# A change to a kernel

A Trainium2 kernel in Tile. Each change is traced through the code before it is run; then its result is given, and at the end why.

## The inputs

From the reference program:

~~~python
D_MODEL = 1024
BATCH = 1
SEQ = 2048
DEPTH = 1
N_MIXERS = 2
EPS = 1e-6
GLA_HEADS = 4
GLA_DK = D_MODEL // 2 // GLA_HEADS
GLA_DV = D_MODEL // GLA_HEADS
GLA_GATE_RANK = 16
GLA_GATE_TAU = 16.0
GLA_CHUNK = 64
GLA_IN = 2 * GLA_HEADS * GLA_DK + GLA_HEADS * GLA_DV + GLA_GATE_RANK + GLA_HEADS * GLA_DV
MLA_HEADS = 8
MLA_NOPE = 128
MLA_ROPE = 64
MLA_V = D_MODEL // MLA_HEADS
MLA_Q_LORA = D_MODEL // 4
MLA_KV_LORA = D_MODEL // 8
MLA_IN = MLA_Q_LORA + MLA_KV_LORA + MLA_ROPE
MLA_SCALE = (MLA_NOPE + MLA_ROPE) ** -0.5
ROPE_THETA = 10000.0
Q_BLOCK = 128
MOE_GROUPS = 8
MOE_PER_GROUP = 8
MOE_EXPERTS = MOE_GROUPS * MOE_PER_GROUP
MOE_TOPK = 2
MOE_FF = D_MODEL // 4
MOE_BLOCK = 128
kernel_name = 'hybrid_gla_mla_hier_moe'
_drawn_inputs = setup_inputs
def setup_inputs(seed: int = 0) -> dict:
    key = jax.random.key(seed)
    ks = jax.random.split(key, 24)
    f32 = jnp.float32
    n_gla = (DEPTH + N_MIXERS - 1) // N_MIXERS
    n_mla = DEPTH // N_MIXERS
    def nrm(k, shape, fan_in):
        return jax.random.normal(k, shape, f32) * (fan_in ** -0.5)
    def gain(k, shape):
        return 1.0 + 0.1 * jax.random.normal(k, shape, f32)
    x = jax.random.normal(ks[0], (BATCH, SEQ, D_MODEL), f32)
    offsets = jax.random.randint(ks[1], (BATCH, 1), 0, 4096, dtype=jnp.int32)
    positions = offsets + jnp.arange(SEQ, dtype=jnp.int32)[None, :]
    return {
        'x': x,
        'positions': positions,
        'attn_norm': gain(ks[2], (DEPTH, D_MODEL)),
        'ffn_norm': gain(ks[3], (DEPTH, D_MODEL)),
        'final_norm': gain(ks[4], (D_MODEL,)),
        'gla_w_in': nrm(ks[5], (n_gla, D_MODEL, GLA_IN), D_MODEL),
        'gla_w_gate': nrm(ks[6], (n_gla, GLA_GATE_RANK, GLA_HEADS * GLA_DK), GLA_GATE_RANK),
        'gla_b_gate': 0.1 * jax.random.normal(ks[7], (n_gla, GLA_HEADS * GLA_DK), f32),
        'gla_out_norm': gain(ks[8], (n_gla, GLA_DV)),
        'gla_w_o': nrm(ks[9], (n_gla, GLA_HEADS * GLA_DV, D_MODEL), GLA_HEADS * GLA_DV),
        'mla_w_in': nrm(ks[10], (n_mla, D_MODEL, MLA_IN), D_MODEL),
        'mla_q_norm': gain(ks[11], (n_mla, MLA_Q_LORA)),
        'mla_w_uq': nrm(ks[12], (n_mla, MLA_Q_LORA, MLA_HEADS, MLA_NOPE + MLA_ROPE), MLA_Q_LORA),
        'mla_kv_norm': gain(ks[13], (n_mla, MLA_KV_LORA)),
        'mla_w_uk': nrm(ks[14], (n_mla, MLA_KV_LORA, MLA_HEADS, MLA_NOPE), MLA_KV_LORA),
        'mla_w_uv': nrm(ks[15], (n_mla, MLA_KV_LORA, MLA_HEADS, MLA_V), MLA_KV_LORA),
        'mla_w_o': nrm(ks[16], (n_mla, MLA_HEADS * MLA_V, D_MODEL), MLA_HEADS * MLA_V),
        'moe_w_group': nrm(ks[17], (DEPTH, D_MODEL, MOE_GROUPS), D_MODEL),
        'moe_w_expert': nrm(ks[18], (DEPTH, D_MODEL, MOE_EXPERTS), D_MODEL),
        'moe_w1': nrm(ks[19], (DEPTH, MOE_EXPERTS, D_MODEL, MOE_FF), D_MODEL),
        'moe_w3': nrm(ks[20], (DEPTH, MOE_EXPERTS, D_MODEL, MOE_FF), D_MODEL),
        'moe_w2': nrm(ks[21], (DEPTH, MOE_EXPERTS, MOE_FF, D_MODEL), MOE_FF),
    }
def setup_inputs(seed=0):
    import zlib
    import numpy as np
    out = dict(_drawn_inputs(seed))
    spreads = {}
    factors = {}
    for name, (base, spread) in spreads.items():
        noise = np.random.default_rng([zlib.crc32(name.encode()), seed]).standard_normal(out[name].shape)
        drawn = base * np.exp(spread * noise) if base else spread * noise
        out[name] = __import__('jax').numpy.asarray(drawn.astype(out[name].dtype))
    for name, factor in factors.items():
        out[name] = (out[name] * factor).astype(out[name].dtype)
    return out
~~~

## The kernel

This version passes the check below. Parts that the changes do not touch are left out, as marked.

~~~python
from collections import deque
from contextlib import ExitStack
import numpy as np
import concourse.bass as bass
import concourse.tile as tile
from concourse import mybir
from concourse._compat import with_exitstack
from concourse.masks import make_identity
F32 = mybir.dt.float32
F32R = mybir.dt.float32r
BF16 = mybir.dt.bfloat16
I32 = mybir.dt.int32
U32 = mybir.dt.uint32
AF = mybir.ActivationFunctionType
OP = mybir.AluOpType
PSUM = bass.MemoryType.PSUM
DRAM = bass.MemoryType.DRAM
S = 2048
D = 1024
NT = S // 128
NK = D // 128
H = 4
DK = 128
DV = 256
RANK = 16
TAU = 16.0
EPS = 1e-6
CH = 64
MID = 32
BLK = 512
NB = S // BLK
E = 64
FF = 256
GR = 8
BIG = 1.0e30
NBIG = 30
NA = 96 + RANK
WARM = 14
W2 = 2 * D
WIDE = (9, 10)
PAIRS = 8
XBS = 3
YS = 3
MERGE = 3
CAP = 96
ROWS = CAP // 16
MORE = 128
SLOTS = CAP + MORE * ((S + 12 - CAP + MORE - 1) // MORE)
NSENT = 4 * S
ORDER = [i % GR * (E // GR) + i // GR for i in range(E)]
NTAIL = 29
LN_EXP = "natural_log_exp_and_others"
def split(nc, hi, lo, src, scale=None, eng=None):
    eng = eng or nc.vector
    if scale is None:
        nc.scalar.activation(hi, src, AF.Copy)
        eng.tensor_tensor(lo, src, hi.bitcast(F32), op=OP.subtract)
    else:
        nc.scalar.activation(hi, src, AF.Copy, scale=scale)
        eng.scalar_tensor_tensor(lo, src, scale, hi.bitcast(F32), op0=OP.mult, op1=OP.subtract)
def mm3(nc, out, x, w, start, stop):
    nc.tensor.matmul(out, x[0], w[0], start=start, stop=False)
    nc.tensor.matmul(out, x[0], w[1], start=False, stop=False)
    nc.tensor.matmul(out, x[1], w[0], start=False, stop=stop)
def rsqrt_mean(nc, pool, ssq, n, width, tag):
    v = pool.tile([128, width], F32, name=tag + "v")
    nc.vector.tensor_scalar(v, ssq, 1.0 / n, EPS, op0=OP.mult, op1=OP.add)
    y = pool.tile([128, width], F32, name=tag + "y")
    nc.scalar.activation(y, v, AF.Ln)
    nc.scalar.activation(y, y, AF.Exp, scale=-0.5)
    t = pool.tile([128, width], F32, name=tag + "t")
    nc.vector.tensor_tensor(t, y, y, op=OP.mult)
    nc.vector.tensor_tensor(t, t, v, op=OP.mult)
    nc.vector.tensor_scalar(t, t, -0.5, 1.5, op0=OP.mult, op1=OP.add)
    nc.vector.tensor_tensor(y, y, t, op=OP.mult)
    return y
def big_tile(big, dtype=F32R):
    return big.tile([128, D], dtype, name="big")
class Slots:
    def __init__(self):
        self.pools, self.owner = [], {}
    def add(self, pool, n):
        self.pools.append([pool, n])
    def tile(self, dtype=F32R):
        for p in self.pools:
            if p[1]:
                p[1] -= 1
                t = big_tile(p[0], dtype)
                self.owner[id(t)] = (p, t)
                return t
        raise AssertionError("no slot is free")
    def free(self, *tiles):
        for t in tiles:
            self.owner.pop(id(t))[0][1] += 1
    def room(self):
        return sum(p[1] for p in self.pools)
def phase_gla(tc, c, a, s, big, ep):
    nc = tc.nc
    with ExitStack() as ctx:
        one = ctx.enter_context(tc.tile_pool(name="g_one", bufs=1, side="right", reuse_waits="tile"))
        wk = ctx.enter_context(tc.tile_pool(name="g_wk", bufs=1, side="right", reuse_waits="tile"))
        vp = ctx.enter_context(tc.tile_pool(name="g_vp", bufs=6, side="right", reuse_waits="tile"))
        sm = ctx.enter_context(tc.tile_pool(name="g_sm", bufs=2, side="right", reuse_waits="tile"))
        ps = ctx.enter_context(tc.tile_pool(name="g_ps", bufs=1, space=PSUM, reuse_waits="tile"))
        ident = c["ident"]
        warm = ps.tile([128, BLK], F32, name="misc", bufs=2)
        for _ in range(11):
            nc.tensor.matmul(warm[:, 0:128], c["ones"], c["ones"], start=True, stop=True)
        g_attn = one.tile([128, NK], F32, name="g_attn")
        nc.scalar.dma_start(g_attn, a["attn_norm"].rearrange("(k p) -> p k", p=128), allow_slow_non_contiguous=True)
        WQ, WV, HT, halves = {}, {}, {}, {}
        def raw_wqk(h, j):
            r = big_tile(big, F32)
            nc.sync.dma_start(r, a["w_qk"][h, :, j * D:(j + 1) * D])
            return r
        def raw_wvr(h, j):
            r = big_tile(big, F32)
            nc.sync.dma_start(r, a["w_vr"][h, :, j * D:(j + 1) * D])
            return r
        def split_w(raw, first, width, store, h, parts=None, eng=None):
            if (h, first, width) not in halves:
                halves[h, first, width] = big_tile(big), big_tile(big)
            hi, lo = halves[h, first, width]
            for i in parts or range(D // width):
                sl = slice(i * width, (i + 1) * width)
                split(nc, hi[:, sl], lo[:, sl], raw[:, sl], g_attn[:, first + i:first + i + 1], eng)
                store[h, first + i] = (hi[:, sl], lo[:, sl])
        def raw_x(b, j):
            r = big_tile(big, F32)
            nc.sync.dma_start(r, a["xT"][b, :, j * D:(j + 1) * D])
            return r
        def split_x(b, j, raw, eng=None):
            hi, lo = big_tile(big), big_tile(big)
            split(nc, hi, lo, raw, eng=eng)
            HT[0, b, j] = (hi, lo)
        def store_x(b, j):
            hi, lo = HT[0, b, j]
            nc.sync.dma_start(s["hT"][b, j, 0], hi.bitcast(F32))
            nc.sync.dma_start(s["hT"][b, j, 1], lo.bitcast(F32))
        def load_x(h, b, j):
            hi, lo = big_tile(big), big_tile(big)
            nc.sync.dma_start(hi.bitcast(F32), s["hT"][b, j, 0])
            nc.sync.dma_start(lo.bitcast(F32), s["hT"][b, j, 1])
            HT[h, b, j] = (hi, lo)
        rx = {}
        def pieces(src, n):
            r = big_tile(big, F32)
            w = D // n
            return r, [lambda i=i: nc.sync.dma_start(r[:, i * w:(i + 1) * w], src[:, i * w:(i + 1) * w]) for i in range(n)]
        def split_half(b, j, raw, i):
            if i == 0:
                HT[0, b, j] = big_tile(big), big_tile(big)
            hi, lo = HT[0, b, j]
            sl = slice(i * BLK, (i + 1) * BLK)
            split(nc, hi[:, sl], lo[:, sl], raw[:, sl])
# ... lines 156 to 167 left out
        onorm = one.tile([128, 2], F32, name="onorm")
# ... lines 169 to 177 left out
        wg = one.tile([128, H * DK], F32R, name="wg")
        aT = one.tile([128, S], F32R, name="aT")
        nc.gpsimd.memset(aT.bitcast(F32), 1.0)
        wa = one.tile([128, NK, NA], F32R, name="wa")
        nc.gpsimd.memset(wa.bitcast(F32), 0.0)
        reset = one.tile([128, BLK], F32, name="reset")
        nc.gpsimd.memset(reset, 1.0)
        nc.gpsimd.memset(reset.rearrange("p (c i) -> p c i", i=CH)[:, :, 0:1], 0.0)
        upto = one.tile([128, 128], I32, name="upto")
        diff = one.tile([128, 128], F32, name="diff")
        nc.gpsimd.iota(diff, pattern=[[1, 128]], base=0, channel_multiplier=-1, allow_small_or_imprecise_dtypes=True)
        ATs = []
        for i in range(2):
            t = one.tile([128, 128], F32, name=f"AT{i}")
# ... lines 192 to 207 left out
        table = [LN_EXP]
        def ln_exp():
            if table[0] != LN_EXP:
                nc.scalar.preload_act_table_set(LN_EXP)
                table[0] = LN_EXP
        rs2 = one.tile([128, NT], F32, name="rs2")
        rsh = one.tile([128, NT], F32, name="rsh")
        DG = {}
        XS = {}
        def load_stats(b, t):
            XS[b, t] = sm.tile([128, D], F32, name="xs") if b else big_tile(big, F32)
            nc.sync.dma_start(XS[b, t], a["x"][b * BLK + t * 128:b * BLK + (t + 1) * 128, :])
        def square(b, t):
            if t == 0:
                XS[b] = sm.tile([128, 4], F32, name="xssq")
            if b == 0 and t > 1:
                nc.vector.scalar_tensor_tensor(XS[b, t], XS[b, t], 1.0, XS[b, t], op0=OP.mult, op1=OP.mult,
                                               accum_out=XS[b][:, t:t + 1])
            else:
                nc.scalar.activation(XS[b, t], XS[b, t], AF.Square, accum_out=XS[b][:, t:t + 1])
        def stats(b):
            ssq = XS[b]
            ln_exp()
            r = rsqrt_mean(nc, sm, ssq, D, 4, "xr")
            sl = slice(4 * b, 4 * b + 4)
            nc.vector.tensor_tensor(rs2[:, sl], r, r, op=OP.mult)
            nc.vector.tensor_scalar(rsh[:, sl], r, 0.5, None, op0=OP.mult)
            DG[b] = one.tile([128, 4, 128], F32, name="dg")
            for t in range(4):
                nc.vector.tensor_scalar(DG[b][:, t, :], ident, r[:, t:t + 1], None, op0=OP.mult)
        PA = {}
        def proj_a(b):
            proj_a_mm(b)
            proj_a_out(b)
        def proj_a_mm(b):
            dg = DG[b]
            p = ps.tile([128, BLK], F32, name="misc", bufs=2)
            for k in range(NK):
                hi, lo = xk(0, b, k)
                nc.tensor.matmul(p[0:NA, :], wa[:, k, :], hi, start=(k == 0), stop=False)
                nc.tensor.matmul(p[0:NA, :], wa[:, k, :], lo, start=False, stop=(k == NK - 1))
            bc = ps.tile([128, BLK], F32, name="misc", bufs=2)
            for t in range(4):
                nc.tensor.matmul(bc[:, t * 128:(t + 1) * 128], c["ones"], dg[:, t, :], start=True, stop=True)
            PA[b] = p, bc
        def proj_a_out(b):
            p, bc = PA[b]
            blk = slice(b * BLK, (b + 1) * BLK)
            r = DG[b].rearrange("p t i -> p (t i)")
            nc.scalar.activation(r, bc, AF.Copy)
            nc.vector.tensor_tensor(p[0:NA, :], p[0:NA, :], r[0:NA], op=OP.mult)
            nc.scalar.activation(aT[0:NA, blk], p[0:NA, :], AF.Copy)
            lo = slice(64, 64 + RANK)
            nc.vector.tensor_tensor(aT[lo, blk], p[lo, :], aT[lo, blk].bitcast(F32), op=OP.subtract)
        def xk(h, b, k):
            hi, lo = HT[h, b, k // 2]
            sl = slice(k % 2 * BLK, (k % 2 + 1) * BLK)
            return hi[:, sl], lo[:, sl]
        Q, K, V, GT, G = {}, {}, {}, {}, {}
        def proj_qk(n, which, k0=0, k1=NK):
            h, b = divmod(n, NB)
            if k0 == 0:
                for w in which:
                    (Q, K)[w][n] = ps.tile([128, BLK], F32, name="pq" if w == 0 else "pk")
            for k in range(k0, k1):
                for w in which:
                    o = slice(w * DK, (w + 1) * DK)
                    hi, lo = WQ[h, k]
                    mm3(nc, (Q, K)[w][n], (hi[:, o], lo[:, o]), xk(h, b, k), k == 0, k == NK - 1)
        PV = {}
        def proj_vr(n, t, k0=0, k1=NK, tag="pvr"):
            h, b = divmod(n, NB)
            if k0 == 0:
                PV[n, t] = ps.tile([128, 512], F32, name=tag, bufs=2)
            sl = slice(t * 128, (t + 1) * 128)
            for k in range(k0, k1):
                hi, lo = xk(h, b, k)
                mm3(nc, PV[n, t], (hi[:, sl], lo[:, sl]), WV[h, k], k == 0, k == NK - 1)
        def proj_vr_out(n, t):
            h, b = divmod(n, NB)
            p = PV[n, t]
            col = slice(4 * b + t, 4 * b + t + 1)
            v = vp.tile([128, 2, DV], F32R, name="v")
            split(nc, v[:, 0, :], v[:, 1, :], p[:, :DV], rs2[:, col])
            V[n, t] = v
            g = vp.tile([128, DV], F32, name="gt")
            nc.scalar.activation(g, p[:, DV:], AF.Tanh, scale=rsh[:, col])
            table[0] = None
            nc.vector.scalar_tensor_tensor(g, g, 1.0, p[:, DV:], op0=OP.add, op1=OP.mult)
            GT[n, t] = g
        NC = BLK // CH
        NP = BLK // 128
        def gates(n):
            h, b = divmod(n, NB)
            z = ps.tile([128, BLK], F32, name="misc", bufs=2)
            nc.tensor.matmul(z, wg[:, h * DK:(h + 1) * DK], aT[:, b * BLK:(b + 1) * BLK], start=True, stop=True)
            t = wk.tile([128, BLK], F32, name="gt_t")
# ... lines 305 to 309 left out
            g = wk.tile([128, BLK], F32, name="gt_g")
            nc.vector.tensor_tensor_scan(g, reset, t, 0.0, OP.mult, OP.add)
            G[n] = (t, g)
        def decays(n):
# ... lines 314 to 316 left out
            qA = wk.tile([128, BLK], F32, name="qA")
            kA = wk.tile([128, BLK], F32, name="kA")
            eI = wk.tile([128, BLK], F32, name="eI")
            eS = wk.tile([128, BLK], F32, name="eS")
            dec = sm.tile([128, NC], F32, name="dec")
            dec2 = sm.tile([128, NP], F32, name="dec2")
# ... lines 323 to 332 left out
        def products(n):
            qA, kA, eI, eS, decp, dec2 = G[n]
            qX = wk.tile([128, NP, 3, CH], F32, name="qX")
            kX = wk.tile([128, NP, 3, CH], F32, name="kX")
            qI = wk.tile([128, 2, NP, 128], F32R, name="qI")
# ... lines 338 to 351 left out
        KS, AT, ST, OG, SSQ = {}, {}, {}, {}, {}
        def chunk1(n, p):
            qA, kA, qX, kX, qI, dec2 = G[n]
            m = ps.tile([128, BLK], F32, name="misc", bufs=2)
# ... lines 356 to 359 left out
            ks = sm.tile([128, 2, 128], F32R, name="ks")
# ... lines 361 to 364 left out
            at = sm.tile([128, 2, 128], F32R, name="at")
            split(nc, at[:, 0, :], at[:, 1, :], f)
            AT[n, p] = at
        def chunk2(n, p):
# ... lines 369 to 373 left out
            pd = ps.tile([128, DV], F32, name="pd")
            mm3(nc, pd, (ks[:, 0, :], ks[:, 1, :]), v2, True, True)
            po = ps.tile([128, DV], F32, name="po")
# ... lines 377 to 380 left out
            st = sm.tile([128, DV], F32, name="st")
# ... lines 382 to 385 left out
            sp = sm.tile([128, 2, DV], F32R, name="sp")
            split(nc, sp[:, 0, :], sp[:, 1, :], st)
            ST[h] = (st, sp)
            if p == 0:
                SSQ[n] = sm.tile([128, 4], F32, name="ossq")
            og = vp.tile([128, DV], F32, name="og", bufs=8)
# ... lines 392 to 394 left out
        def epi_a(n):
            b = n % NB
            sl = slice(4 * b, 4 * b + 4)
            w = sm.tile([128, 4], F32, name="orw")
            nc.vector.tensor_tensor(w, SSQ[n], rs2[:, sl], op=OP.mult)
            ln_exp()
            r = rsqrt_mean(nc, sm, w, DV, 4, "or")
            nc.vector.scalar_tensor_tensor(w, r, 0.5, rs2[:, sl], op0=OP.mult, op1=OP.mult)
            for p in range(4):
                nc.vector.tensor_scalar(OG[n, p], OG[n, p], w[:, p:p + 1], None, op0=OP.mult)
        def epi_b(n):
            h, b = divmod(n, NB)
            hi, lo = big_tile(big), big_tile(big)
            for half in range(2):
                m = ps.tile([128, BLK], F32, name="misc", bufs=2)
                for p in range(4):
                    nc.tensor.transpose(m[:, p * 128:(p + 1) * 128], OG[n, p][:, half * 128:(half + 1) * 128], ident)
                v = lambda x: x.rearrange("q (p f i) -> q p f i", p=4, f=2)[:, :, half, :]
                split(nc, v(hi), v(lo), m.rearrange("q (p i) -> q p i", i=128), onorm[:, half:half + 1])
            for i, x in enumerate((hi, lo)):
                nc.sync.dma_start(s["oT"][4 * b:4 * b + 4, i, :, h * DV:(h + 1) * DV].rearrange("t q f -> q t f"),
                                  x.bitcast(F32).rearrange("q (t f) -> q t f", f=DV))
        def init_table():
            t = big_tile(big, I32)
            v = t.rearrange("p (n w) -> p n w", w=2)
            nc.gpsimd.memset(v[:, :, 0:1], NSENT)
            nc.gpsimd.memset(v[:, :, 1:2], 0)
            left, at = SLOTS * E // 128, 0
            while left:
                n = min(left, D // 2)
                nc.sync.dma_start(s["table"][at:at + 128 * n].rearrange("(p n) w -> p n w", p=128), v[:, 0:n, :])
                left, at = left - n, at + 128 * n
        N = H * NB
        todo = deque()
        def step():
            if todo:
                for f, *args in todo.popleft():
                    f(*args)
        def push(n):
            todo.append([(chunk1, n, 0)])
            for p in range(3):
                todo.append([(chunk2, n, p), (chunk1, n, p + 1)])
            todo.append([(chunk2, n, 3)])
        pool = nc.gpsimd
        def raws(b, js):
            rx.update({(b, j): raw_x(b, j) for j in js})
        def steps(k):
            for _ in range(k):
                step()
# ... lines 444 to 695 left out
        pm = {0: [ps.tile([128, 512], F32, name=t) for t in ("pq", "pk")],
              1: [ps.tile([128, 512], F32, name="pvr", bufs=2) for _ in range(2)]}
# ... lines 698 to 715 left out
class OutProj:
    def __init__(self, tc, a, s, slots):
        self.nc, self.a, self.s, self.slots = tc.nc, a, s, slots
        self.raw, self.w, self.o, self.x1 = {}, {}, {}, {}
    def raw_wo(self, ks):
        for k in ks:
            self.raw[k] = self.slots.tile(F32)
            self.nc.sync.dma_start(self.raw[k], self.a["w_o"][k * 128:(k + 1) * 128, :])
    def split_wo(self, ks, eng=None):
        for k in ks:
            self.w[k] = self.slots.tile(), self.slots.tile()
            split(self.nc, *self.w[k], self.raw[k], eng=eng)
            self.slots.free(self.raw[k])
    def load_o(self, t):
        self.o[t] = self.slots.tile(), self.slots.tile()
        for i, x in enumerate(self.o[t]):
            self.nc.sync.dma_start(x.bitcast(F32), self.s["oT"][t, i])
    def load_x(self, t):
        self.x1[t] = self.slots.tile(F32)
        self.nc.sync.dma_start(self.x1[t], self.a["x"][t * 128:(t + 1) * 128, :])
    def mm(self, pm, t, k0, k1):
        hi, lo = self.o[t]
        for k in range(k0, k1):
            sl = slice(k * 128, (k + 1) * 128)
            whi, wlo = self.w[k]
            for xo, w in ((hi, whi), (hi, wlo), (lo, whi)):
                for i in range(2):
                    self.nc.tensor.matmul(pm[i], xo[:, sl], w[:, i * 512:(i + 1) * 512],
                                          start=(k == 0 and w is whi and xo is hi), stop=(k == NK - 1 and xo is lo))
            if t == NT - 1:
# ... lines 746 to 748 left out
    def add(self, pm, t):
        for i in range(2):
            sl = slice(i * 512, (i + 1) * 512)
            self.nc.vector.tensor_tensor(self.x1[t][:, sl], pm[i], self.x1[t][:, sl], op=OP.add)
def phase_out(tc, c, a, s, slots, ep, ex, one):
    nc = tc.nc
    with ExitStack() as ctx:
        sm = ctx.enter_context(tc.tile_pool(name="r_sm", bufs=2, side="right", reuse_waits="tile"))
        ps = ctx.enter_context(tc.tile_pool(name="r_ps", bufs=1, space=PSUM, reuse_waits="tile"))
        ident = c["ident"]
        wr = one.tile([128, NK, GR + E], F32, name="wr")
        nc.scalar.dma_start(wr, a["w_router"].rearrange("(k p) r -> p k r", p=128))
        gcol = one.tile([128, NK], F32, name="gcol")
        nc.scalar.dma_start(gcol, a["ffn_norm"].rearrange("(k p) -> p k", p=128), allow_slow_non_contiguous=True)
        gff = slots.tile(F32)
        nc.sync.dma_start(gff, bass.AP(tensor=a["ffn_norm"].tensor, offset=a["ffn_norm"].offset, ap=[[0, 128], [1, D]]))
        iota = one.tile([128, 128], F32, name="iota")
        nc.gpsimd.iota(iota, pattern=[[1, 128]], base=0, channel_multiplier=0, allow_small_or_imprecise_dtypes=True)
        slot = one.tile([128, CAP], F32, name="slot")
        nc.gpsimd.iota(slot.rearrange("p (a b) -> p a b", b=ROWS), pattern=[[1, 16], [16, ROWS]], base=0, channel_multiplier=0,
                       allow_small_or_imprecise_dtypes=True)
        diff = one.tile([128, 128], F32, name="rdiff")
        nc.gpsimd.iota(diff, pattern=[[1, 128]], base=0, channel_multiplier=-1, allow_small_or_imprecise_dtypes=True)
        before = one.tile([128, 128], BF16, name="before")
        nc.gpsimd.tensor_scalar(before, diff, 0.0, None, op0=OP.is_gt)
        ones = one.tile([128, 128], BF16, name="onesb")
        nc.gpsimd.memset(ones, 1.0)
        seen = one.tile([128, E], BF16, name="seen")
        nc.gpsimd.memset(seen, 0.0)
        first = one.tile([1, E], F32, name="first")
        nc.gpsimd.iota(first.rearrange("p (a b c) -> p a b c", a=GR // 4, b=4), pattern=[[0, GR // 4], [4, 4], [0, E // GR]], base=0,
                       channel_multiplier=0, allow_small_or_imprecise_dtypes=True)
        nc.gpsimd.tensor_copy(seen[0:1, :], first)
        ent = one.tile([128, NT, 2, 2], I32, name="ent")
        nc.gpsimd.iota(ent[:, :, :, 0], pattern=[[128, NT], [0, 2]], base=0, channel_multiplier=1)
        spacer = one.tile([1, 1], F32, name="spacer")
        scat = []
        nc.scalar.preload_act_table_set(LN_EXP)
        PM, X, LG, HT, R = {}, {}, {}, {}, {}
        def out_proj(t, k0, k1):
            if k0 == 0:
                PM[t] = [ps.tile([128, 512], F32, name=f"pm{i}", bufs=2) for i in range(2)]
            ep.mm(PM[t], t, k0, k1)
        def add(t):
            if t in PM:
                ep.add(PM[t], t)
        def stat(t):
            h = slots.tile(F32)
            ssq = sm.tile([128, 1], F32, name="ssq")
            nc.scalar.activation(h, ep.x1[t], AF.Square, accum_out=ssq)
            X[t] = (h, rsqrt_mean(nc, sm, ssq, D, 1, "r"))
        def store(t):
            nc.sync.dma_start(s["X"][t * 128:(t + 1) * 128, :], ep.x1[t])
        def finish(t):
            add(t)
            stat(t)
            store(t)
        def norm(t):
            h, r = X[t]
            nc.vector.scalar_tensor_tensor(h, ep.x1[t], r, gff, op0=OP.mult, op1=OP.mult)
            nc.sync.dma_start(s["h"][t * 128:(t + 1) * 128, :], h)
            slots.free(h, ep.x1[t])
        def transpose(t):
            hT = slots.tile(F32)
            for i in range(2):
                p = ps.tile([128, 512], F32, name="ptr", bufs=2)
                for k in range(4):
                    kk = 4 * i + k
                    nc.tensor.transpose(p[:, k * 128:(k + 1) * 128], ep.x1[t][:, kk * 128:(kk + 1) * 128], ident)
                nc.scalar.activation(hT[:, i * 512:(i + 1) * 512], p, AF.Copy)
            HT[t] = hT
        def logits(t):
            pl = ps.tile([128, 2 * E], F32, name="pl")[:, 0:GR + E]
            for k in range(NK):
                nc.tensor.matmul(pl, HT[t][:, k * 128:(k + 1) * 128], wr[:, k, :], start=(k == 0), stop=(k == NK - 1))
            LG[t] = sm.tile([128, GR + E], F32, name="lg")
            nc.vector.tensor_scalar(LG[t], pl, X[t][1], None, op0=OP.mult)
            slots.free(HT[t])
        def choose(t):
            lg = LG[t]
            mx = sm.tile([128, 2, 8], F32, name="mx")
            gi = sm.tile([128, 8], U32, name="gi")
            nc.vector.max(mx[:, 0, :], lg[:, 0:GR])
            nc.vector.max_index(gi, mx[:, 0, :], lg[:, 0:GR])
            gif = sm.tile([128, 1], F32, name="gif")
            nc.vector.tensor_copy(gif, gi[:, 0:1])
            pen = sm.tile([128, GR], F32, name="pen")
            nc.vector.tensor_scalar(pen, iota[:, :GR], gif, None, op0=OP.is_equal)
            nc.vector.tensor_scalar(pen, pen, 2 * BIG, -BIG, op0=OP.mult, op1=OP.add)
            le = sm.tile([128, E], F32, name="le")
            nc.vector.tensor_tensor(le.rearrange("p (g e) -> p g e", g=GR),
                                    lg[:, GR:].rearrange("p (g e) -> p g e", g=GR),
                                    pen[:, :, None].to_broadcast([128, GR, E // GR]), op=OP.min)
            ei = sm.tile([128, 8], U32, name="ei")
            nc.vector.max(mx[:, 1, :], le)
            neg = sm.tile([128, 2], F32, name="neg")
            nc.vector.tensor_scalar(neg, mx[:, :, 0], -1.0, None, op0=OP.mult)
            nc.vector.max_index(ei, mx[:, 1, :], le)
            ef = sm.tile([128, 2], F32, name="ef")
            nc.vector.tensor_copy(ef, ei[:, 0:2])
            oh = sm.tile([128, 2, E], BF16, name="oh")
            for i in range(2):
                nc.vector.tensor_scalar(oh[:, i, :], iota[:, :E], ef[:, i:i + 1], None, op0=OP.is_equal)
            m = sm.tile([128, E], BF16, name="m")
            nc.vector.tensor_tensor(m, oh[:, 0, :], oh[:, 1, :], op=OP.add)
            R[t] = (m, oh, ef, mx, neg)
        def weigh(t):
            mx, neg = R[t][3:]
            lg = LG[t]
            ex = sm.tile([128, 2, 8], F32, name="ex")
            sums = sm.tile([128, 2], F32, name="sums")
            nc.scalar.activation(ex[:, 0, :], lg[:, 0:GR], AF.Exp, bias=neg[:, 0:1], accum_out=sums[:, 0:1])
            nc.scalar.activation(ex[:, 1, :], mx[:, 1, :], AF.Exp, bias=neg[:, 1:2], accum_out=sums[:, 1:2])
            rc = sm.tile([128, 3], F32, name="rc")
            nc.vector.reciprocal(rc[:, 0:2], sums)
            p = sm.tile([128, 3], F32, name="p")
            nc.vector.tensor_scalar(p[:, 0:2], ex[:, 1, 0:2], rc[:, 1:2], None, op0=OP.mult)
            nc.vector.tensor_tensor(p[:, 2:3], p[:, 0:1], p[:, 1:2], op=OP.add)
            nc.vector.reciprocal(rc[:, 2:3], p[:, 2:3])
            nc.vector.tensor_scalar(ent[:, t, :, 1].bitcast(F32), p[:, 0:2], rc[:, 2:3], rc[:, 0:1], op0=OP.mult, op1=OP.mult)
        def place(t):
            address(t, rank(t))
            put(t)
        def rank(t):
            m, oh = R[t][:2]
            pr = ps.tile([128, 2 * E], F32, name="prk")[:, 0:E]
            nc.tensor.matmul(pr, before, m, start=True, stop=False)
            nc.tensor.matmul(pr, ones, seen, start=False, stop=True)
            pos = sm.tile([128, 2], F32, name="pos")
            pj = sm.tile([128, E], F32, name="pj")
            for i in range(2):
                nc.vector.scalar_tensor_tensor(pj, pr, 1.0, oh[:, i, :], op0=OP.mult, op1=OP.mult,
                                               accum_out=pos[:, i:i + 1])
            return pos
        ADDR = {}
        def address(t, pos):
            m, ef = R[t][0], R[t][2]
            ADDR[t] = one.tile([128, 2], I32, name=f"addr{t}") if t >= NT - MERGE else sm.tile([128, 2], I32, name="addr")
            nc.vector.scalar_tensor_tensor(ADDR[t], pos, float(E), ef, op0=OP.mult, op1=OP.add)
            nc.vector.tensor_tensor(seen, seen, m, op=OP.add)
        def put(t):
            addr = ADDR[t]
            for i in range(2):
                nc.gpsimd.memset(spacer, 0.0)
                st = nc.gpsimd.indirect_dma_start(
                    out=s["table"], out_offset=bass.IndirectOffsetOnAxis(ap=addr[:, i:i + 1], axis=0),
                    in_=ent[:, t, i, :], in_offset=None)
                for o in scat:
                    tc.declare_no_dep(st.ins, o.ins, reason="every slot is written once")
                scat.append(st)
        MG = {}
        def part(t, pos):
            oh = R[t][1]
            both = slots.tile(F32)
            rhs = both[:, 0:4 * E].rearrange("p (i w e) -> p i w e", i=2, w=2)
            at = both[:, 4 * E:4 * E + 2 * CAP].rearrange("p (i c) -> p i c", i=2)
            for i in range(2):
                nc.vector.tensor_scalar(at[:, i, :], slot, pos[:, i:i + 1], None, op0=OP.is_equal)
                for w, v in enumerate((gone[:, t - NT + MERGE:t - NT + MERGE + 1], ent[:, t, i, 1:2].bitcast(F32))):
                    nc.scalar.activation(rhs[:, i, w, :], oh[:, i, :], AF.Copy, scale=v)
            MG[t] = both, at, rhs
        def merge(p, ts):
            for t in ts:
                both, at, rhs = MG[t]
                for i in range(2):
                    nc.tensor.matmul(p[0:CAP], at[:, i, :], rhs[:, i].rearrange("p w e -> p (w e)"),
                                     start=(t == NT - MERGE and i == 0), stop=(t == NT - 1 and i == 1))
                slots.free(both)
        def merged(p, early):
            nc.vector.tensor_tensor(s["tok"], p[0:CAP, 0:E], early[:, :, 0], op=OP.add)
            nc.vector.tensor_tensor(s["gate"], p[0:CAP, E:], early[:, :, 1].bitcast(F32), op=OP.add)
        s["tok"] = one.tile([CAP, E], I32, name="tok")
        s["gate"] = one.tile([CAP, E], F32, name="gate")
        gone = one.tile([128, MERGE], F32, name="gone")
        nc.gpsimd.iota(gone, pattern=[[128, MERGE]], base=S - 128 * MERGE - NSENT, channel_multiplier=1, allow_small_or_imprecise_dtypes=True)
        for t in (2, 3):
            ep.load_o(t)
            ep.load_x(t)
        L = NT - 1
        early = one.tile([CAP, E, 2], I32, name="early")
        nc.vector.tensor_tensor(wr, wr, gcol[:, :, None].to_broadcast([128, NK, GR + E]), op=OP.mult)
        for t in range(2):
            finish(t)
# ... lines 932 to 964 left out
        for b in range(ROWS):
            nc.sync.dma_start(early[b:CAP:ROWS], s["table"].rearrange("(p e) w -> p e w", e=E)[16 * b:16 * (b + 1)])
# ... lines 967 to 972 left out
        hs = slots.tile(F32)
# ... lines 974 to 976 left out
        logits(L)
        nc.scalar.activation(hs, hs, AF.Copy, scale=X[L][1])
        last = ps.tile([128, 2 * E], F32, name="pl")
        address(L - 1, pos)
        nc.sync.dma_start(s["h"][L * 128:(L + 1) * 128, :], hs)
        store(L)
        slots.free(hs, ep.x1[L])
# ... lines 984 to 988 left out
        merge(last, (L,))
        merged(last, early)
        address(L, pos)
        pc = ps.tile([128, 2 * E], F32, name="pl")[:, 0:E]
        nc.tensor.matmul(pc, ones, seen, start=True, stop=True)
        nc.vector.tensor_copy(s["counts"], pc)
        def rest():
            for t in range(NT - MERGE, NT):
                put(t)
        return rest
class Experts:
    def __init__(self, tc, a):
        self.nc, self.a = tc.nc, a
        self.slots, self.n = deque(), 0
        self.raw, self.w = {}, {}
        order = []
        for e in range(E + 1):
            order += [(e, 0), (e, 1), (e - 1, 2)]
        self.order = [x for x in order if 0 <= x[0] < E]
        self.fetched = self.done = 0
    def add(self, pool, n):
        self.slots.extend([pool] * n)
        self.n += n
    def tile(self, dtype):
        p = self.slots.popleft()
        return p.tile([128, W2], dtype, name="wide"), p
    def fetch(self, most):
        while self.fetched < len(self.order) and self.fetched - self.done < most:
            e, j = self.order[self.fetched]
            self.fetched += 1
            self.raw[e, j] = self.tile(F32)
            self.nc.sync.dma_start(self.raw[e, j][0], self.a["w_moe"][ORDER[e], j])
    def split(self, e, j, late=None):
        r, p = self.raw.pop((e, j))
        (hi, ph), (lo, pl) = self.tile(F32R), self.tile(F32R)
        self.nc.scalar.activation(hi, r, AF.Copy)
        if late:
            late()
        self.nc.vector.tensor_tensor(lo, r, hi.bitcast(F32), op=OP.subtract)
        self.done += 1
        self.slots.append(p)
        self.w[e, j] = hi, lo, (ph, pl)
    def use(self, e, j):
        hi, lo, pools = self.w.pop((e, j))
        self.slots.extend(pools)
        return hi, lo
def phase_moe(tc, c, a, s, ex, plan, rest):
    nc = tc.nc
    with ExitStack() as ctx:
        wk = ctx.enter_context(tc.tile_pool(name="m_wk", bufs=2, side="right", reuse_waits="tile"))
        ps = ctx.enter_context(tc.tile_pool(name="m_ps", bufs=1, space=PSUM, reuse_waits="tile"))
        left = ctx.enter_context(tc.tile_pool(name="wide_l", bufs=WIDE[1], side="left", reuse_waits="tile"))
        xp = ctx.enter_context(tc.tile_pool(name="m_x", bufs=1, side="left", reuse_waits="tile"))
        ex.add(left, WIDE[1])
        ident = c["ident"]
        tok = s["tok"]
        xbs = [xp.tile([128, D], F32, name=f"xb{i}") for i in range(XBS)]
        spacer = wk.tile([1, 2], F32, name="spacer2", bufs=1)
        scat = []
        XT, HID, UP, HT, PD, Y = {}, {}, {}, {}, {}, {}
        def gather(e):
            if e >= E:
                return
            if e < XBS:
                nc.gpsimd.memset(xbs[e][0:CAP, :], 0.0)
            nc.gpsimd.indirect_dma_start(
                out=xbs[e % XBS][0:CAP, :], out_offset=None, in_=s["h"],
                in_offset=bass.IndirectOffsetOnAxis(ap=tok[:, ORDER[e]:ORDER[e] + 1], axis=0),
                bounds_check=S - 1, oob_is_err=False)
        def xtrans(e):
            if e >= E:
                return
            p = ps.tile([128, NK, 128], F32, name="ptr")
            x = xbs[e % XBS]
            for k in range(NK):
                nc.tensor.transpose(p[:, k, 0:CAP], x[0:CAP, k * 128:(k + 1) * 128], ident[0:CAP, 0:CAP])
            hi, lo = (xp.tile([128, NK, CAP], F32R, name=n, bufs=2) for n in ("xhi", "xlo"))
            split(nc, hi, lo, p[:, :, 0:CAP])
            XT[e] = hi, lo
        def up(e, j):
            if j == 0:
                UP[e] = ps.tile([128, 512], F32, name="pu", bufs=2)
            hi, lo = XT[e]
            whi, wlo = ex.use(e, j)
            for i in range(4):
                k = 4 * j + i
                ws = slice(i * 512, (i + 1) * 512)
                mm3(nc, UP[e][0:CAP, :], (hi[:, k, :], lo[:, k, :]), (whi[:, ws], wlo[:, ws]), k == 0, k == NK - 1)
        def act(e):
            g = wk.tile([128, FF], F32, name="sg", bufs=1)
            nc.scalar.activation(g[0:CAP], UP[e][0:CAP, 0:FF], AF.Silu)
            HID[e] = wk.tile([128, FF], F32, name="hid")
            nc.vector.tensor_tensor(HID[e][0:CAP], g[0:CAP], UP[e][0:CAP, FF:], op=OP.mult)
        def htrans(e):
            p = ps.tile([128, 2, 128], F32, name="pht")
            for k in range(2):
                nc.tensor.transpose(p[:, k, 0:CAP], HID[e][0:CAP, k * 128:(k + 1) * 128], ident[0:CAP, 0:CAP])
            ht = wk.tile([128, 2, 2, 128], F32R, name="ht", bufs=1)
            split(nc, ht[:, 0, :, 0:CAP], ht[:, 1, :, 0:CAP], p[:, :, 0:CAP])
            HT[e] = ht
        def down_mm(e):
            PD[e] = ps.tile([128, D], F32, name="pd")
            ht, (whi, wlo) = HT[e], ex.use(e, 2)
            for k in range(2):
                for i in range(2):
                    ws = slice(k * D + i * 512, k * D + (i + 1) * 512)
                    mm3(nc, PD[e][0:CAP, i * 512:(i + 1) * 512], (ht[:, 0, k, 0:CAP], ht[:, 1, k, 0:CAP]),
                        (whi[:, ws], wlo[:, ws]), k == 0, k == 1)
        def down(e):
            Y[e] = xp.tile([128, D], F32, name="y", bufs=YS)
            nc.scalar.activation(Y[e][0:CAP, :], PD[e][0:CAP, :], AF.Copy, scale=s["gate"][:, ORDER[e]:ORDER[e] + 1])
        def scatter(e):
            st = nc.gpsimd.indirect_dma_start(
                out=s["X"], out_offset=bass.IndirectOffsetOnAxis(ap=tok[:, ORDER[e]:ORDER[e] + 1], axis=0),
                in_=Y[e][0:CAP, :], in_offset=None, bounds_check=S - 1, oob_is_err=False, compute_op=OP.add)
            for i, o in enumerate(scat):
                if i % GR != e % GR:
                    tc.declare_no_dep(st.ins, o.ins, reason="experts of different groups share no token")
            scat.append(st)
        def after_gathers():
            nc.gpsimd.memset(spacer[:, 0:1], 0.0)
            nc.vector.tensor_copy(spacer[:, 1:2], spacer[:, 0:1])
        warm = ps.tile([128, 512], F32, name="pu", bufs=2)
# ... lines 1112 to 1115 left out
        for _ in range(WARM):
            nc.tensor.matmul(warm[:, 0:128], ident, ident, start=True, stop=True)
        ex.split(0, 1)
        gather(2)
        rest()
        xtrans(0)
        gather(XBS)
        for e in range(E + 1):
            live = e < E
# ... lines 1125 to 1131 left out
            xtrans(e + 1)
            gather(e + 1 + XBS)
            if e + 1 < E:
                ex.split(e + 1, 0)
# ... lines 1136 to 1151 left out
def plan_more(tc, s, one):
    nc = tc.nc
    ci = one.tile([128, E], I32, name="ci")
    nc.vector.tensor_scalar(ci, s["counts"], float(MORE - 1 - CAP), None, op0=OP.add)
    nc.vector.tensor_single_scalar(ci, ci, 7, op=OP.arith_shift_right)
    more = one.tile([128, E], F32, name="more")
    nc.vector.tensor_copy(more, ci)
    on = one.tile([128, E], F32, name="on")
    nc.vector.memset(on, 1.0)
    end = one.tile([128, E], F32, name="end")
    nc.vector.tensor_tensor_scan(end, on, more, 0.0, OP.mult, OP.add)
    row = one.tile([128, 1], F32, name="row")
    nc.gpsimd.iota(row, pattern=[[0, 1]], base=0, channel_multiplier=1, allow_small_or_imprecise_dtypes=True)
    past = one.tile([128, E], F32, name="past")
    acc = one.tile([128, 2], F32, name="acc")
    junk = one.tile([128, E], F32, name="junk")
    nc.vector.tensor_scalar(past, end, row, None, op0=OP.is_le)
    nc.vector.scalar_tensor_tensor(junk, past, 1.0, on, op0=OP.mult, op1=OP.mult, accum_out=acc[:, 0:1])
    nc.vector.scalar_tensor_tensor(junk, past, 1.0, more, op0=OP.mult, op1=OP.mult, accum_out=acc[:, 1:2])
    todo = one.tile([128, 2], I32, name="todo")
# ... lines 1172 to 1174 left out
    tl = one.tile([1, 256], I32, name="tl")
    nc.sync.dma_start(tl, s["todo"].rearrange("(o p) w -> o (p w)", o=1))
    total = one.tile([1, 1], I32, name="total")
    nc.vector.tensor_copy(total, end[0:1, E - 1:E])
    tab = one.tile([128, 2], I32, name="tab")
    return tl, total, tab
def phase_more(tc, c, a, s, slots):
    nc = tc.nc
    with ExitStack() as ctx:
        ps = ctx.enter_context(tc.tile_pool(name="o_ps", bufs=1, space=PSUM, reuse_waits="tile"))
        ident = c["ident"]
        tl, total, tab = s["plan"]
        w = [slots.tile(F32) for _ in range(6)]
        x, xt, y, small = own = [slots.tile(F32) for _ in range(4)]
# ... lines 1189 to 1191 left out
        with tc.For_i(0, n, 1) as i:
            SP = [mybir.EngineType.SP]
# ... lines 1194 to 1202 left out
            for j in range(2):
                p = ps.tile([128, 512], F32, name="p", bufs=2)
# ... lines 1205 to 1207 left out
            pu = ps.tile([128, 512], F32, name="pu")
# ... lines 1209 to 1213 left out
            p = ps.tile([128, 256], F32, name="pt")
# ... lines 1215 to 1217 left out
            for j in range(2):
                p = ps.tile([128, 512], F32, name="p", bufs=2)
# ... lines 1220 to 1227 left out
def phase_tail(tc, c, a, s, slots, gf):
    nc = tc.nc
    GRP = 4
    with ExitStack() as ctx:
        sm = ctx.enter_context(tc.tile_pool(name="t_sm", bufs=2, side="right", reuse_waits="tile"))
        junk = [slots.tile(F32) for _ in range(2)]
        X, SS, R = {}, {}, {}
        def load(t):
            X[t] = slots.tile(F32)
            nc.sync.dma_start(X[t], s["X"][t * 128:(t + 1) * 128, :])
        def square(t):
            if t % GRP == 0:
                SS[t // GRP] = sm.tile([128, GRP], F32, name="ssq")
            nc.scalar.activation(junk[t % 2], X[t], AF.Square, accum_out=SS[t // GRP][:, t % GRP:t % GRP + 1])
        def root(g):
            v = sm.tile([128, GRP], F32, name="v")
            nc.vector.tensor_scalar(v, SS[g], 1.0 / D, EPS, op0=OP.mult, op1=OP.add)
            y = sm.tile([128, GRP], F32, name="r")
            nc.scalar.activation(y, v, AF.Ln)
            nc.scalar.activation(y, y, AF.Exp, scale=-0.5)
            R[g] = v, y
        def refine(g):
            v, y = R[g]
            u = sm.tile([128, GRP], F32, name="u")
            nc.vector.tensor_tensor(u, y, y, op=OP.mult)
            nc.vector.tensor_tensor(u, u, v, op=OP.mult)
            nc.vector.tensor_scalar(u, u, -0.5, 1.5, op0=OP.mult, op1=OP.add)
            nc.vector.tensor_tensor(y, y, u, op=OP.mult)
        def norm(t):
            g, i = divmod(t, GRP)
            nc.vector.scalar_tensor_tensor(X[t], X[t], R[g][1][:, i:i + 1], gf, op0=OP.mult, op1=OP.mult)
            nc.sync.dma_start(a["out"][t * 128:(t + 1) * 128, :], X[t])
        NG = NT // GRP
# ... lines 1261 to 1279 left out
def trunk(ctx, tc, a):
    nc = tc.nc
    dram = ctx.enter_context(tc.tile_pool(name="dram", bufs=1, space=DRAM))
    s = {
        "hT": dram.tile([NB, NK // 2, 2, 128, D], F32, name="s_hT"),
        "oT": dram.tile([NT, 2, 128, D], F32, name="s_oT"),
        "h": dram.tile([S, D], F32, name="s_h"),
        "table": dram.tile([SLOTS * E, 2], I32, name="s_table"),
        "todo": dram.tile([128, 2], I32, name="s_todo"),
        "X": dram.tile([S, D], F32, name="s_X"),
    }
    consts = ctx.enter_context(tc.tile_pool(name="consts", bufs=1))
    ctx.enter_context(tc.manual_schedule())
    c = {"ident": consts.tile([128, 128], F32, name="ident"), "ones": consts.tile([128, 128], F32, name="ones")}
    nc.vector.memset(c["ones"], 1.0)
    make_identity(nc, c["ident"])
    s["counts"] = consts.tile([128, E], F32, name="counts")
    nc.scalar.preload_act_table_set(LN_EXP)
    plan = one = right = None
    with ExitStack() as main:
        big = main.enter_context(tc.tile_pool(name="bigs", bufs=NBIG, side="left"))
# ... lines 1301 to 1304 left out
        plan = ctx.enter_context(tc.tile_pool(name="plan", bufs=1, side="right", reuse_waits="tile"))
        one = ctx.enter_context(tc.tile_pool(name="r_one", bufs=1, side="right", reuse_waits="tile"))
        right = ctx.enter_context(tc.tile_pool(name="wide_r", bufs=WIDE[0], side="right", reuse_waits="tile"))
# ... lines 1308 to 1311 left out
    with ExitStack() as main:
        big = main.enter_context(tc.tile_pool(name="tails", bufs=NTAIL, side="left", reuse_waits="tile"))
        slots = Slots()
        slots.add(big, NTAIL)
        gf = slots.tile(F32)
# ... lines 1317 to 1327 left out
    def heads(m):
        return m.reshape(NK, 128, H, -1).transpose(2, 1, 0, 3).reshape(H, 128, -1)
# ... lines 1330 to 1341 left out
def kernel(**inputs):
    import concourse.bacc as bacc
    from concourse.bass_utils import run_bass_kernel_spmd
    nc = bacc.Bacc("TRN2", target_bir_lowering=False, num_devices=1)
    arrays = layout(inputs)
    a = {n: nc.dram_tensor(n, v.shape, mybir.dt.from_np(v.dtype), kind="ExternalInput").ap() for n, v in arrays.items()}
    a["out"] = nc.dram_tensor("out", (S, D), F32, kind="ExternalOutput").ap()
    with tile.TileContext(nc) as tc:
        trunk(tc, a)
    r = run_bass_kernel_spmd(nc, [arrays], core_ids=[0])
    return np.asarray(r.results[0]["out"]).reshape(1, S, D)
~~~

## The check

Each version is built for the chip and then run in the instruction-level simulator with its race detector on. The run must end, and the outputs must be finite and agree with the reference within bounds. A version can fail by a data race, a semaphore race, a deadlock, NaN or inf, wrong values, a read of memory that it has not written, or a refusal by the build. The simulator fills memory that was never written with NaN and refuses most reads of bytes that still belong to an earlier tile. Tile gives a tile its slot at its first write; tiles of one tag take their slots in the order in which the code first writes them, while other ready work may be reordered; a deadlock over slots is found when the kernel is built. The race detector takes semaphore waits and drains, with what follows from them, as order. Queue order serves between TensorE's matmuls and transposes, except in the row-tile case below; on another engine it does not order a compute instruction's write after an earlier compute instruction's read, whatever the distance. It also counts as data races, when nothing orders them, two engines on one PSUM bank and 32-partition quadrant, reads included; two matmuls from different row tiles of one tiling mode into one bank and quadrant; and two Pool instructions in which different Q7 cores both read or both write the same 16 partitions, the cores being counted from each operand's start partition. A wait on an engine's compute instruction covers its earlier compute instructions. Most reads of SBUF or PSUM bytes last written under another tensor's name are refused, padding included.

## Change 1, to the kernel above

~~~diff
--- before.py
+++ after.py
@@ -43,7 +43,8 @@
 YS = 3
 MERGE = 3
 CAP = 96
-ROWS = CAP // 16
+DEAL = [(w, (0, 16, 32, 56)[w]) for w in range(4)] + [(64 + w, (8, 24, 40, 48)[w]) for w in range(4)]
+DEAL += [(32 + w, 64 + 8 * w) for w in range(4)]
 MORE = 128
 SLOTS = CAP + MORE * ((S + 12 - CAP + MORE - 1) // MORE)
 NSENT = 4 * S
@@ -764,9 +765,10 @@
         nc.sync.dma_start(gff, bass.AP(tensor=a["ffn_norm"].tensor, offset=a["ffn_norm"].offset, ap=[[0, 128], [1, D]]))
         iota = one.tile([128, 128], F32, name="iota")
         nc.gpsimd.iota(iota, pattern=[[1, 128]], base=0, channel_multiplier=0, allow_small_or_imprecise_dtypes=True)
-        slot = one.tile([128, CAP], F32, name="slot")
-        nc.gpsimd.iota(slot.rearrange("p (a b) -> p a b", b=ROWS), pattern=[[1, 16], [16, ROWS]], base=0, channel_multiplier=0,
-                       allow_small_or_imprecise_dtypes=True)
+        slot = one.tile([128, 128], F32, name="slot")
+        nc.gpsimd.memset(slot[:, CAP:], -1.0)
+        for row, at in DEAL:
+            nc.gpsimd.iota(slot[:, row:row + 32:4], pattern=[[1, 8]], base=at, channel_multiplier=0, allow_small_or_imprecise_dtypes=True)
         diff = one.tile([128, 128], F32, name="rdiff")
         nc.gpsimd.iota(diff, pattern=[[1, 128]], base=0, channel_multiplier=-1, allow_small_or_imprecise_dtypes=True)
         before = one.tile([128, 128], BF16, name="before")
@@ -776,7 +778,7 @@
         seen = one.tile([128, E], BF16, name="seen")
         nc.gpsimd.memset(seen, 0.0)
         first = one.tile([1, E], F32, name="first")
-        nc.gpsimd.iota(first.rearrange("p (a b c) -> p a b c", a=GR // 4, b=4), pattern=[[0, GR // 4], [4, 4], [0, E // GR]], base=0,
+        nc.gpsimd.iota(first.rearrange("p (a b) -> p a b", a=GR), pattern=[[1, GR], [0, E // GR]], base=0,
                        channel_multiplier=0, allow_small_or_imprecise_dtypes=True)
         nc.gpsimd.tensor_copy(seen[0:1, :], first)
         ent = one.tile([128, NT, 2, 2], I32, name="ent")
@@ -901,7 +903,7 @@
             oh = R[t][1]
             both = slots.tile(F32)
             rhs = both[:, 0:4 * E].rearrange("p (i w e) -> p i w e", i=2, w=2)
-            at = both[:, 4 * E:4 * E + 2 * CAP].rearrange("p (i c) -> p i c", i=2)
+            at = both[:, 4 * E:4 * E + 2 * 128].rearrange("p (i c) -> p i c", i=2)
             for i in range(2):
                 nc.vector.tensor_scalar(at[:, i, :], slot, pos[:, i:i + 1], None, op0=OP.is_equal)
                 for w, v in enumerate((gone[:, t - NT + MERGE:t - NT + MERGE + 1], ent[:, t, i, 1:2].bitcast(F32))):
@@ -911,21 +913,23 @@
             for t in ts:
                 both, at, rhs = MG[t]
                 for i in range(2):
-                    nc.tensor.matmul(p[0:CAP], at[:, i, :], rhs[:, i].rearrange("p w e -> p (w e)"),
+                    nc.tensor.matmul(p, at[:, i, :], rhs[:, i].rearrange("p w e -> p (w e)"),
                                      start=(t == NT - MERGE and i == 0), stop=(t == NT - 1 and i == 1))
                 slots.free(both)
         def merged(p, early):
-            nc.vector.tensor_tensor(s["tok"], p[0:CAP, 0:E], early[:, :, 0], op=OP.add)
-            nc.vector.tensor_tensor(s["gate"], p[0:CAP, E:], early[:, :, 1].bitcast(F32), op=OP.add)
-        s["tok"] = one.tile([CAP, E], I32, name="tok")
-        s["gate"] = one.tile([CAP, E], F32, name="gate")
+            nc.vector.tensor_tensor(s["tok"], p[:, 0:E], early[:, :, 0], op=OP.add)
+            nc.vector.tensor_tensor(s["gate"], p[:, E:], early[:, :, 1].bitcast(F32), op=OP.add)
+        s["tok"] = one.tile([128, E], I32, name="tok")
+        s["gate"] = one.tile([128, E], F32, name="gate")
         gone = one.tile([128, MERGE], F32, name="gone")
         nc.gpsimd.iota(gone, pattern=[[128, MERGE]], base=S - 128 * MERGE - NSENT, channel_multiplier=1, allow_small_or_imprecise_dtypes=True)
         for t in (2, 3):
             ep.load_o(t)
             ep.load_x(t)
         L = NT - 1
-        early = one.tile([CAP, E, 2], I32, name="early")
+        early = one.tile([128, E, 2], I32, name="early")
+        nc.gpsimd.memset(early[CAP:, :, 0], NSENT)
+        nc.gpsimd.memset(early[CAP:, :, 1], 0)
         nc.vector.tensor_tensor(wr, wr, gcol[:, :, None].to_broadcast([128, NK, GR + E]), op=OP.mult)
         for t in range(2):
             finish(t)
@@ -962,8 +966,8 @@
         logits(L - 1)
         choose(L - 1)
         out_proj(L, 6, NK)
-        for b in range(ROWS):
-            nc.sync.dma_start(early[b:CAP:ROWS], s["table"].rearrange("(p e) w -> p e w", e=E)[16 * b:16 * (b + 1)])
+        for row, at in DEAL:
+            nc.sync.dma_start(early[row:row + 32:4], s["table"].rearrange("(p e) w -> p e w", e=E)[at:at + 8])
         add(L)
         weigh(L - 1)
         address(L - 2, pos)
@@ -1052,7 +1056,7 @@
             if e < XBS:
                 nc.gpsimd.memset(xbs[e][0:CAP, :], 0.0)
             nc.gpsimd.indirect_dma_start(
-                out=xbs[e % XBS][0:CAP, :], out_offset=None, in_=s["h"],
+                out=xbs[e % XBS], out_offset=None, in_=s["h"],
                 in_offset=bass.IndirectOffsetOnAxis(ap=tok[:, ORDER[e]:ORDER[e] + 1], axis=0),
                 bounds_check=S - 1, oob_is_err=False)
         def xtrans(e):
@@ -1096,11 +1100,11 @@
                         (whi[:, ws], wlo[:, ws]), k == 0, k == 1)
         def down(e):
             Y[e] = xp.tile([128, D], F32, name="y", bufs=YS)
-            nc.scalar.activation(Y[e][0:CAP, :], PD[e][0:CAP, :], AF.Copy, scale=s["gate"][:, ORDER[e]:ORDER[e] + 1])
+            nc.scalar.activation(Y[e][0:CAP, :], PD[e][0:CAP, :], AF.Copy, scale=s["gate"][0:CAP, ORDER[e]:ORDER[e] + 1])
         def scatter(e):
             st = nc.gpsimd.indirect_dma_start(
                 out=s["X"], out_offset=bass.IndirectOffsetOnAxis(ap=tok[:, ORDER[e]:ORDER[e] + 1], axis=0),
-                in_=Y[e][0:CAP, :], in_offset=None, bounds_check=S - 1, oob_is_err=False, compute_op=OP.add)
+                in_=Y[e], in_offset=None, bounds_check=S - 1, oob_is_err=False, compute_op=OP.add)
             for i, o in enumerate(scat):
                 if i % GR != e % GR:
                     tc.declare_no_dep(st.ins, o.ins, reason="experts of different groups share no token")
~~~

### Trace

1. The hunks, in order.
- Constants: `ROWS` goes, `DEAL` arrives with 12 pairs (row, at).
- `slot` grows from [128, 96] to [128, 128]; one memset of columns 96:128 and 12 strided iotas on GpSimd.
- `first`: start offsets of the ranks become the group number 0..7.
- `part`: `at` widens to 2×128 columns of `both`.
- `merge`, `merged`: the matmul and the adds cover 128 partitions; `s["tok"]`, `s["gate"]` and `early` become 128 rows; two GpSimd memsets on `early[96:]`.
- The loads of `early`: 12 DMAs of 8 table rows, partition step 4.
- `gather`: destination is the whole `xbs` tile.
- `down`: the scale is cut to `[0:CAP]`.
- `scatter`: source is the whole `Y[e]`.

2. Is `DEAL` a one-to-one map of slots 0..95 onto rows 0..95? The pairs are (0,0), (1,16), (2,32), (3,56), (64,8), (65,24), (66,40), (67,48), (32,64), (33,72), (34,80), (35,88). The `at` values are all twelve multiples of 8 from 0 to 88, each covering 8 slots. Row w with `row:row + 32:4` gives w, w+4, …, w+28, so w = 0..3 fill 0..31; the others fill 64..95 and 32..63. The last slice, `35:67:4`, ends at 63, and `67:99:4` ends at 95. Every row below 96 is written once.

3. `slot`. Column `row + 4j` receives `at + j` from `pattern=[[1, 8]]`. The load `early[row:row + 32:4]` puts table row `at + j` on partition `row + 4j`. For (64,8), j = 3: column 76 holds 11 and partition 76 holds slot 11. The two maps agree. Columns 96..127 hold -1.0, which no `pos` equals, so those columns of `at` are zero. All writers start at partition 0, so each Q7 core keeps its own 16 partitions.

4. `first`. The value is the group index g for columns 8g..8g+7, from 0 to 7, exact in bf16. The old maximum was 12, and `SLOTS` still budgets `S + 12`, so the table holds every address. Slots below the offset keep the `NSENT` that `init_table` wrote. `plan_more` uses `counts`, which includes the offset through `seen`, and `CAP` is still 96.

5. `part` and `merge`. `at` spans columns 256..511 of a 1024-column tile, beside `rhs` at 0..255. The stationary operand `at[:, i, :]` is [128, 128], the moving one has 128 columns, and the output `last` is [128, 2·64] fp32, 512 bytes within one bank. The first matmul, `t == 13 and i == 0`, has `start=True` and now covers all four quadrants; later ones add. Rows 96..127 of `p` come out as zero and are written.

6. `early`. Partitions 0..95 come from the 12 DMAs, partitions 96..127 from the memsets: word 0 is `NSENT` = 8192, word 1 is 0. `merged` then gives `tok[96:]` = 8192 and `gate[96:]` = 0.0. Do the two memsets clash between Q7 cores? Both operands start at partition 96, so the cores are counted alike. The start of 96 with 32 partitions is one whole quadrant. The DMAs step partitions in dim 0, as the old `early[b:CAP:ROWS]` did with step 6; the Trainium skill, in "DMA: Bandwidth & Descriptors", warns about partition steps in later dims, and none occurs here. In `merged`, `p` is in PSUM and `early` starts at partition 0, so each add has one SBUF input.

7. Space. `slot` grows by 128 bytes per partition. `tok`, `gate` and `early` change only in partition count, which leaves their bytes per partition alone.

8. `gather`. Offsets are now 128 rows, the destination 128 rows. Rows 96..127 carry index 8192, above `bounds_check=S - 1` = 2047, and with `oob_is_err=False` they are skipped. The memset still covers `xbs[e][0:CAP, :]`, so rows 96..127 of `xbs` stay unwritten. Does anything read them? `xtrans` reads `x[0:CAP, k * 128:(k + 1) * 128]` only. Here the unwritten rows are a destination, and no read follows.

9. `down`. The scale `s["gate"][0:CAP, …]` has 96 partitions, matching `PD[e][0:CAP, :]`. The write is `nc.scalar.activation(Y[e][0:CAP, :], …)`, and among the printed lines it is the sole writer of `Y[e]`. The tile is `xp.tile([128, D], F32, name="y", bufs=YS)`, three slots of 4 KiB per partition.

10. `scatter`. The source operand is now `in_=Y[e]`, partitions 0..127. Who writes partitions 96..127 under the name of this tile? For e = 0, 1, 2 the slots are new to the tag `y`, in pool `m_x` on the left side, where the `bigs` pool lay before. The 128-row tiles of that pool, or nothing at all, wrote those bytes last. For e = 3 the slot of `Y[0]` returns, and again only rows 0..95 are written; the same holds at e = 63. So rows 96..127 never belong to a `y` tile. The call order of `down` and `scatter` lies in the lines left out of `phase_moe`.

11. Does the bounds check close this? `tok[96:]` = 8192 is out of range, so those rows are not added into `s["X"]`, and the values would be right if the rows were left unfetched. The bound applies to the offset on the destination side; the source is a plain access pattern with `in_offset=None`, naming all 128 rows. Whether a skipped destination row also drops its source read, the Trainium skill does not say. In the earlier version sentinel rows existed too, but they lay within 0..95, which `down` writes, so that version gives no evidence either way. By the printed operand, the instruction declares a read of 32 × 4 KiB that no instruction wrote under this tile's name, and the check refuses such a read, padding included.

12. Remaining places. The `declare_no_dep` edges are unchanged: experts of different groups still share no token, and valid indices within one scatter stay unique. No block with waits was removed, as the old iota and the 6 loads are replaced by tracked writes to the same tiles. `phase_more` reads slots from 96 up in lines left out; `CAP` and the table layout it depends on are the same.

13. Weighing. The remapping of slots, the merge and the gather close on printed lines. The open fault is `in_=Y[e]` in `scatter`, met at the first scatter, e = 0, on every schedule, provided the source is checked over its whole access pattern. If only rows with valid indices are fetched, nothing else found stands in the way and the version passes. A build refusal of the strided iota or the memsets at partition 96 would come earlier but has no support in the steps above. The forecast is a refused read of rows 96..127 of `Y[0]`, with a pass as the second outcome.

Verdict before the run: it reads memory that it has not written, or goes out of bounds (chance of passing: 36 in 100).

### Result

The version read memory that it had not written, or went out of bounds.

~~~text
RuntimeError: Attempt to read data for sbuf tensor y_9602 (id: 1538) accessed memory that's potentially conflicting with
  - big_6838 (line 79, id: 1030)
~~~

## Trying a fix

Step 10 found it: y_9602 (id 1538) is a `Y` tile; big_6838 (id 1030, line 79, the big tile's line) last wrote bytes of its rows 96..127, which `in_=Y[e]` reads. A repair that keeps the 128-row scatter must write those rows; three persistent tiles need it only once.

~~~diff
--- before.py
+++ after.py
@@ -1048,4 +1048,5 @@
         tok = s["tok"]
         xbs = [xp.tile([128, D], F32, name=f"xb{i}") for i in range(XBS)]
+        ybs = [xp.tile([128, D], F32, name=f"y{i}") for i in range(YS)]
         spacer = wk.tile([1, 2], F32, name="spacer2", bufs=1)
         scat = []
@@ -1100,5 +1101,7 @@
                         (whi[:, ws], wlo[:, ws]), k == 0, k == 1)
         def down(e):
-            Y[e] = xp.tile([128, D], F32, name="y", bufs=YS)
+            Y[e] = ybs[e % YS]
+            if e < YS:
+                nc.vector.memset(Y[e][CAP:, :], 0.0)
             nc.scalar.activation(Y[e][0:CAP, :], PD[e][0:CAP, :], AF.Copy, scale=s["gate"][0:CAP, ORDER[e]:ORDER[e] + 1])
         def scatter(e):
~~~

Before each of the first three scatters, the memset writes rows 96..127 and the activation rows 0..95 of the same named tile. Later uses rewrite only rows 0..95, and the zeros persist. Space stays at three 4 KiB slots per partition. Rewriting a tile must wait for its scatter three experts earlier, as `xbs` already relies on. The main risk is a later fault in the remapping or left-out lines, hidden so far; a pass is likely. Chance of passing: 85 in 100.

The patched version passed the check.

The pass confirms that giving rows 96..127 of `Y[e]` a writer under its own name cures the refused read; the patched version was not run on a chip. The 128-row scatter stays, for three extra Vector memsets. The forecast's "Before each of the first three scatters" rests on left-out calls of `down` and `scatter`. Rows 96..127 of the `xbs` tiles remain unset before `gather`, harmless while `xtrans` reads only `x[0:CAP, …]`.

## Why change 1 failed

The rule is the check's: most reads of bytes last written under another tensor's name are refused, padding included. The index 8192 in `tok[96:]`, above `bounds_check=S - 1`, does not exempt the source rows in the simulator. The earlier kernel was protected by `in_=Y[e][0:CAP, :]`, the very rows that `down` writes.

Likely only the checker objects, as rows whose index is out of bounds should add nothing to `s["X"]` (not run on a chip).

The trace in hindsight. Step 10 decided it, by asking who writes partitions 96..127 of `Y[e]` and naming `bigs` as the earlier owner. The failing run settles step 11's doubt for the simulator: out-of-range offsets do not spare the source rows; for the chip it stays open. It also clears step 13's possible build refusal of the strided iotas and the memsets at partition 96. The patched version keeps `out=xbs[e % XBS]` with the memset of `[0:CAP, :]`, and its pass is in line with step 8, where the skipping was inferred from the argument names. Steps 10 (call order) and 12 (`phase_more`) leaned on left-out lines and said so; step 9 limited "sole writer" to the printed lines.

To carry over. When a read is widened to the whole tile, as an indirect scatter's SBUF source is here, check that every partition it names is written under that tile's name before the read, even rows whose offsets are out of bounds. With a tile taken afresh per trip, that write is owed on every trip.
